# A change to a kernel

A Trainium2 kernel in raw Bass. Each change is traced through the code before it is run; then its result is given, and at the end why.

## The inputs

From the reference program:

~~~python
D_MODEL = 1024
BATCH = 1
SEQ = 256
DEPTH = 2
N_MEM = 256
EPS = 1e-6
NEG_INF = -1e30
Q_BLOCK = 128
DIFF_HEADS = 8
DIFF_QK_DIM = 64
DIFF_V_DIM = 2 * DIFF_QK_DIM
DIFF_QK_WIDTH = 2 * DIFF_HEADS * DIFF_QK_DIM
DIFF_WIDTH = DIFF_HEADS * DIFF_V_DIM
DIL_GROUPS = ((128, 1), (512, 4), (2048, 16))
N_DIL_GROUPS = len(DIL_GROUPS)
DIL_HEADS = 4
DIL_HEAD_DIM = 128
DIL_WIDTH = DIL_HEADS * DIL_HEAD_DIM
DIL_QKV_WIDTH = N_DIL_GROUPS * DIL_WIDTH
MEM_HEADS = 4
MEM_HEAD_DIM = 128
MEM_WIDTH = MEM_HEADS * MEM_HEAD_DIM
N_BRANCH = 3
REL_BUCKETS = 32
REL_MAX_DIST = 1024
N_BIAS_HEADS = DIFF_HEADS + N_DIL_GROUPS * DIL_HEADS
IN_SIZES = (DIFF_QK_WIDTH, DIFF_QK_WIDTH, DIFF_WIDTH, DIFF_WIDTH,
            DIL_QKV_WIDTH, DIL_QKV_WIDTH, DIL_QKV_WIDTH, DIL_WIDTH,
            MEM_WIDTH, MEM_WIDTH, N_BRANCH * D_MODEL)
N_IN = sum(IN_SIZES)
DEPTH_2 = 4
N_MIXERS = 3
HEAD_DIM = 64
RMS_EPS = 1e-6
SWA_Q_HEADS = D_MODEL // HEAD_DIM
SWA_KV_HEADS = SWA_Q_HEADS // 4
def setup_inputs(seed=0):
    out = dict(first_inputs(seed))
    for name, value in second_inputs(seed + 1).items():
        if name != "x":
            out[name + "_2"] = value
    return out
def setup_inputs(seed=0):
    import zlib
    import numpy as np
    out = dict(_drawn_inputs(seed))
    spreads = {}
    factors = {'g_norm': 3.313,
     'g_mem': 8.0,
     'swa_sinks_2': 8.0,
     'gla_b_gate_2': 5.036,
     'gla_head_norm_2': 5.271}
    for name, (base, spread) in spreads.items():
        noise = np.random.default_rng([zlib.crc32(name.encode()), seed]).standard_normal(out[name].shape)
        drawn = base * np.exp(spread * noise) if base else spread * noise
        out[name] = __import__('jax').numpy.asarray(drawn.astype(out[name].dtype))
    for name, factor in factors.items():
        out[name] = (out[name] * factor).astype(out[name].dtype)
    return out
~~~

## The kernel

This version passes the check below. Parts that the changes do not touch are left out, as marked.

~~~python
import math
from contextlib import ExitStack
import numpy as np
import concourse.bass as bass
from concourse import mybir
F32 = mybir.dt.float32
F32R = mybir.dt.float32r
ALU = mybir.AluOpType
ACT = mybir.ActivationFunctionType
AXX = mybir.AxisListType.X
P = 128
D = 1024
# ... lines 13 to 21 left out
LOOK = 4
# ... lines 23 to 34 left out
def constants():
# ... lines 36 to 39 left out
    oh = (bucket(rel)[None, :] == np.arange(32)[:, None]).astype(np.float32)
# ... lines 41 to 136 left out
        self.ps, self.S, self.W = ps, S, W
# ... lines 138 to 141 left out
        self.ps, self.S, self.W = s.ps[:, k, :], s.S[:, 520 * k:520 * k + 514], s.W[:, 768 * k:768 * k + 512]
        self.ps_free, self.S_free, self.W_free = s.ps_free, s.S_free, s.W_free
class TA:
    def __init__(self, hi, lo):
        self.hi, self.lo = hi, lo
        self.tok = [[[], []] for _ in range(8)]
        self.tok_hi = [[[], []] for _ in range(8)]
        self.free = [[] for _ in range(8)]
    def write(self, b0, nb, toks, ts=(0, 1), hi=None):
# ... lines 151 to 156 left out
    def waits(self, b0, nb):
        return [t for b in range(b0, b0 + nb) for t in self.free[b]]
class Sub:
    def __init__(self, A, b0):
        self.A, self.b0 = A, b0
# ... lines 162 to 164 left out
    def waits(self, b, n):
        return self.A.waits(self.b0 + b, n)
# ... lines 167 to 183 left out
class Memory:
    def __init__(self, nc, ctx, I, C, out):
        def sb(name, shape, dt=F32):
            return ctx.enter_context(nc.sbuf_tensor(name, shape, dt))
        self.I, self.C, self.out = I, C, out
# ... lines 189 to 191 left out
        self.X = sb("X", [P, 2, D])
# ... lines 193 to 206 left out
        self.rmem = sb("rmem", [P, 2])
# ... lines 208 to 210 left out
        self.S = [sb(f"S{j}", [P, 1040]) for j in range(2)]
# ... lines 212 to 216 left out
        self.scratch = nc.dram_tensor("bias_scratch", (20, P, 512), F32, kind="Internal").ap()
def cseg(w, r0, nk, segs):
    res, at = [], 0
# ... lines 220 to 225 left out
def layer1_pieces(I, l):
# ... lines 227 to 230 left out
    def mkv(l):
        for u in range(2):
            add(("mkv", l, u), I["w_mem_kv"][l], D, [(u * 512, 512)])
    if l == 0:
        mkv(0)
        mkv(1)
# ... lines 237 to 298 left out
def spread(main, extra, skip, end):
# ... lines 300 to 303 left out
    for i, m in enumerate(main):
# ... lines 305 to 321 left out
class Order:
    def __init__(self, M, tally, eng):
        self.M, self.e, self.at, self.up = M, Engine(eng), tally.at, tally.up
        self.HT, self.OT = TA(M.HTh, M.HTl), TA(M.OTh, M.OTl)
        self.slots = [Slot(M.AB[j], M.S[j], M.W[j]) for j in range(2)]
        for j, sl in enumerate(self.slots):
            sl.j = j
        self.gfree, self.gheld, self.gage = [[] for _ in range(4)], [False] * 4, [0] * 4
        self.pfree, self.pbusy = [[] for _ in range(NB)], [False] * NB
        self.smn, self.nid = 0, 0
        self.pend, self.live, self.place, self.age = [], [None] * 2, list(self.slots), 0
        self.stream = weight_stream(M.I)
        self.piece, self.half, self.halves, self.adaq, self.held, self.steps = 0, 0, [], [], 0, 0
# ... lines 335 to 341 stand in the diff
        self.later, self.rests, self.early, self.soon, self.seats = [], [], None, [], False
        self.seat, self.clk, self.loose = None, {"PE": 0, "DVE": 0, "ACT": 0}, []
        self.afree, self.aheld, self.bclk = [[] for _ in range(4)], [False] * 4, [0] * 8
    def h_none(self, *a):
        pass
    h_load = h_memset = h_piece = h_split = h_rest = h_ada = h_ada_sum = h_mm = h_mm1 = h_none
    h_copy = h_silu = h_tanh = h_gate = h_square = h_rstd = h_mean = h_pow = h_rows = h_none
    h_tr = h_affine = h_split_tr = h_cols = h_lam = h_btab = h_bias = h_addx = h_resid = h_none
    h_mod_T = h_xa = h_gu0 = h_gu0_tr = h_amod = h_narrow = h_rope = h_kvT = h_none
    h_gu = h_down = h_down1 = h_end = h_none
    h_diff = h_mem = h_dil = h_four = h_bring = h_w16 = h_sel = h_foxz = h_gla = h_mask = h_identr = h_fin = h_glaz = h_none
    def new(self, sem):
        self.nid += 1
        return sem, self.nid
    def gbank(self):
        if self.seats:
            g = min((self.bclk[g], self.gage[g], g) for g in range(4) if not self.gheld[g])[2]
            self.gage[g], self.bclk[g] = max(self.gage) + 1, max(self.bclk[g], self.clk["PE"]) + 0.7
            return g
        g = min((self.gage[g], g) for g in range(4) if not self.gheld[g])[1]
        self.gage[g] = max(self.gage) + 1
        return g
    def smc(self, n):
        if self.smn % SM + n > SM:
            self.smn += SM - self.smn % SM
        a = self.smn % SM
        self.smn += n
        return self.M.sm[:, a:a + n]
    def blk(self, n):
        return Blk(self, n)
    def mk_blk(self, n):
        def fits():
            return any(not any(self.pbusy[k:k + n]) for k in range(NB - n + 1)) and (
                self.pbusy.count(False) >= n + 2 or not self.busy())
        if self.seats and self.busy() and not fits():
            self.advance(lambda: fits() or not self.busy())
        return Blk(self, n)
    def busy(self):
        return bool(self.pend) or bool(self.loose) or any(x is not None for x in self.live)
    def spend(self, engine, us, ready=0):
# ... lines 382 to 385 left out
    def bank_free(self, b):
        return self.gfree[b] if b < 4 else self.afree[b - 4]
# ... lines 388 to 392 left out
    def hand_back(self, b, free, at):
        self.bclk[b] = at
        if b < 4:
            self.gfree[b], self.gheld[b] = free, False
# ... lines 397 to 407 left out
    def advance(self, done=None):
        while done is None or not done():
# ... lines 410 to 416 left out
            for u in [u for u in self.live if u is not None] + self.loose:
                engine, what, kc, us, after = u["ops"][u.s]
                if what in ("pv", "y") and not u["there"](what) or what == "tr" and u.kind == "bring" and not u["there"]():
                    continue
                at, bank = max(u["ends"][u.s if after < 0 else after] + (self.slack if engine == "PE" else 0.1), self.clk[engine]), None
# ... lines 422 to 449 left out
            {"four": self.four, "bring": self.bring, "gla": self.gla, "fin": self.fin, "mem": self.mem, "dil": self.dil,
# ... lines 451 to 520 left out
        self.soon = [x for x in self.soon if x[0] > 0]
# ... lines 522 to 525 left out
    def fetch(self):
# ... lines 527 to 541 left out
        elif kind == "w":
# ... lines 543 to 546 left out
            if self.early:
                self.early -= 1
# ... lines 549 to 561 left out
        done = ("ve_ada", p.ada)
# ... lines 563 to 575 left out
    def urgent(self):
        for k, (_, n, _) in enumerate(self.halves):
# ... lines 578 to 595 left out
    def rest(self):
        for p in self.rests:
            self.rest1(p)
        self.rests = []
    def refill(self, n=LOOK + 1):
        while len(self.halves) < n and self.held + len(self.halves) < NSPL and self.piece < len(self.stream):
            self.fetch()
    def take(self, key, ahead=True):
        if ahead:
            self.refill()
        elif not self.halves:
            self.refill(1)
# ... lines 608 to 614 left out
    def give(self, n, used):
        self.held -= 1
        self.spl_free[n % NSPL] = [used]
    def ada_sums(self, age=6):
        while self.adaq and self.steps - self.adaq[0][4] >= age and not all(self.gheld):
            l, u, b, acc, _ = self.adaq.pop(0)
            g = self.gbank()
            summed, m = ("pe_ada", (l, u)), ("ve_mod", (l, u))
            self.h_ada_sum(g, b, acc, self.gfree[g], summed, l, u, m)
            b.release([summed])
            self.gfree[g] = [m]
            if u == 11:
                self.h_amod(l, m, ("ve_mod", (l, "a")))
                self.modq.append(l)
    def mod_rows(self):
        l = self.modq.pop(0)
        g, b = self.gbank(), self.mk_blk(1)
        tr, have = self.new("pe_tr"), self.new("ac_tr")
        self.h_mod_T(g, b, l, self.gfree[g], ("ve_mod", (l, "a")), tr, have)
        self.gfree[g] = [have]
        self.mod_ev[l] = self.load("POOL", f"mod{l}", self.M.mrows[l], b.a[0:64, 0:P], [have])
        b.release([self.mod_ev[l]])
    def mod_row(self, l, c):
        while l not in self.mod_ev:
            if not self.modq:
                self.ada_sums(0)
            self.mod_rows()
        b, src = self.mk_blk(4), self.M.mrows[l, c:c + 8, :].rearrange("c p -> (c p)")
        b.tok = [self.load("POOL", f"mr{l}_{c}", b.a, src.unsqueeze(0).to_broadcast([P, D]), b.w + [self.mod_ev[l]])]
        return b
    def modulated(self, l, jn):
        return Norm(self, self.mod_row(l, 48 + 8 * jn), self.mod_row(l, 24 * jn))
    def gemm(self, A, b0, key, K, modes, evac):
        if self.seats:
            self.advance(lambda: self.gheld.count(False) > 2)
        gs, nk = [], K // P
        for _ in range(2):
            gs.append(self.gbank())
            self.gheld[gs[-1]] = True
        for kk in range(0, nk, 2):
            end = kk == nk - 2
            n, lo = self.take(key)
# ... lines 657 to 662 stand in the diff
            if kk == 2 and self.deferred:
                self.deferred.pop()()
            if kk % 4 == 2:
                if end:
                    for b in range(b0, b0 + nk):
                        A.free[b] = [used]
                    for g in range(modes == "TT", 2):
                        self.evacuate(gs[g], evac, g, used)
                self.ada_sums()
            if kk == 4 and self.modq:
                self.mod_rows()
            self.tick()
        return used
    def evacuate(self, b, evac, g, full):
        self.gfree[b], self.gheld[b], self.gage[b] = evac(g, self.M.GB[b], full), False, max(self.gage) + 1
        self.bclk[b] = max(self.clk["PE"] + 0.7, self.clk["ACT"])
    def ev_copy(self, blk):
        def f(g, ps, full):
            done = self.new("ac_ev")
            self.spend("ACT", 0.62, self.clk["PE"])
            self.h_copy(blk.a[:, g * 512:g * 512 + 512], ps[:, :], full, blk.w, done)
            blk.tok = blk.tok + [done]
            return [done]
        return f
# ... lines 687 to 691 left out
        done = self.new("ve_ev")
        self.spend("DVE", 0.7, self.spend("ACT", 0.62, self.clk["PE"]))
        self.h_silu(blk.a[:, g * 512:g * 512 + 512], ps[:, :], full, blk.w, self.new("ac_ev"), done)
        blk.tok = blk.tok + [done]
        return [done]
    def load(self, queue, name, dst, src, waits=()):
        ev = (name, "in")
        self.h_load(queue, ev, dst, src, waits)
        return ev
    def mean(self, t, N):
        q, done = self.smc(1), self.new("ve_n")
        self.h_mean(q, N.n4[:, 2 * t:2 * t + 1], N.n4[:, 2 * t + 1:2 * t + 2], N.sq[t], done)
        return q, done
    def rstd(self, q, have, r=None):
        r = self.smc(1) if r is None else r
        done = self.new("po_r")
        self.h_pow(q, r, have, done)
        return r, done
    def square(self, N, t, u, src, ready, tmp):
        done = self.new("ac_sq")
        self.h_square(tmp, src, ready, N.n4[:, 2 * t + u:2 * t + u + 1], done)
        N.sq[t].append(done)
        tmp.release([done])
    def times_gain(self, N, t, u, src, ready):
        if N.row[t] is None:
            N.row[t] = self.mk_blk(4)
        c, done = slice(u * 512, u * 512 + 512), self.new("ve_n")
        self.h_xa(N.row[t].a[:, c], src, N.A.a[:, c], ready, N.A.tok + N.row[t].w, done)
        N.row[t].tok = N.row[t].tok + [done]
    def row_gain(self, name, src, queue="POOL"):
        b = self.mk_blk(4)
        b.tok = [self.load(queue, name, b.a, src.unsqueeze(0).to_broadcast([P, D]), b.w)]
        return b
    def rstd_of(self, ss, n, mult, ready):
        ms, r = self.smc(n), self.smc(n)
        mean, done = self.new("ve_n"), self.new("po_r")
        self.h_rstd(ss, ms, r, n, mult, ready, mean, done)
        return r, done
    def tr4(self, src, ready):
        g, tr = self.gbank(), self.new("pe_tr")
        self.h_tr(g, src, ready, self.gfree[g], tr)
        return g, tr
    def affine(self, t, c, g, tr, scol, bcol, ctok, hn=False):
        tmp, have = self.mk_blk(2), self.new("ac_tr" if c else "ve_tr")
        self.h_affine(g, tmp, c, hn, scol, bcol, tr, ctok, have)
        self.gfree[g] = [have]
        return tmp, have
    def split_tr(self, t, c, g, dst, tmp, have, const=1.0):
        hi, lo = self.new("ac_tr"), self.new("ve_tr")
        src = (self.M.GB[g][:, :] if tmp is None else tmp.a).rearrange("p (k q) -> p k q", k=4)
        self.h_split_tr(dst.hi[:, 4 * c:4 * c + 4, t * P:t * P + P], dst.lo[:, 4 * c:4 * c + 4, t * P:t * P + P],
                        src, const if tmp is None else None, have, dst.waits(4 * c, 4), hi, lo)
        if tmp is None:
            self.gfree[g] = [lo]
        else:
            tmp.release([lo])
        dst.write(4 * c, 4, [lo], (t,), [hi])
    def to_T(self, src, ready, dst, scol=None, bcol=None, const=1.0, ctok=(), nk=8, hn=False):
        for t in range(2):
            for c in range(nk // 4):
# ... lines 752 to 755 left out
                self.split_tr(t, c, g, dst, tmp, have, const)
        return [tr]
    def turn(self, last, make, head):
        head.ahead = False
        self.early = 2
# ... lines 761 to 772 left out
        self.rest()
        self.early = None
# ... lines 775 to 779 left out
        for i in range(n):
            self.refill()
            head(1, i)
    def normed(self, N):
        def make(t):
            self.xtok[t] = N.nx[t] + N.sq[t]
            q, have = self.mean(t, N)
            self.rest()
            self.refill(4 + t)
# ... lines 789 to 791 left out
            row, done = N.row[t], [self.new("ve_n"), self.new("ve_n")]
            for c in range(2):
                w = slice(c * 512, c * 512 + 512)
                if N.B is None:
                    self.h_rows(row.a[:, w], self.M.X[:, t, w], r, N.A.a[:, w], ALU.mult, [tr] + N.nx[t] + N.A.tok + row.w,
                                done[c])
                else:
                    self.h_rows(row.a[:, w], row.a[:, w], r, N.B.a[:, w], ALU.add, [tr] + row.tok + N.B.tok, done[c])
# ... lines 800 to 803 left out
            def part(c):
# ... lines 805 to 807 left out
                return lambda: self.split_tr(t, c, g, self.HT, None, tr)
            return part
        return make
    def apart(self, A, key, evac):
        return Apart(self, A, key, evac)
# ... lines 813 to 820 stand in the diff
        zero = self.new("ve_set")
        self.h_memset(vr, 0.0, zero)
        rows = ((0, 64, I["norm_gain_2"].rearrange("l j (a p) -> (l j a) p", p=P)),
                (64, 72, I["c_2"].rearrange("l (a p) -> (l a) p", p=P)),
                (72, 74, I["gla_head_norm_2"].rearrange("l (a p) -> (l a) p", p=P)))
        for r0, r1, src in rows:
            tvr = ("vr", r0)
            self.h_load("SP", tvr, vr[r0:r1, :], src, [zero])
# ... lines 829 to 838 stand in the diff
        ohb = self.mk_blk(4)
        rbb = self.mk_blk(3)
        oh, dmk, rbt = ohb.a[0:32, 0:512], ohb.a[0:20, 512:1024], rbb.a[0:32, 0:20]
        toh = self.load("POOL", "oh", oh, C["onehot"])
        tdm = self.load("POOL", "dm", dmk, C["dilmask"])
        trb = self.load("POOL", "rb", rbt, I["rel_bias"])
        self.tconst = self.new("ve_set")
        self.h_memset(M.ones[:, :], 1.0, self.new("ve_set"))
        self.h_memset(M.mhalf[:, :], -0.5, self.tconst)
        self.tid, self.tidr = tid, self.new("ac_set")
        self.h_identr(tid, self.tidr)
# ... lines 850 to 884 stand in the diff
        if n and "bias" not in u.kw:
            if len(self.bias_at) < n:
                return False
            self.get_bias(u)
        return True
    def no_bias(self, u, free):
        for r, _ in u["bias"]:
            self.bias_free[r] = free
# ... lines 893 to 903 left out
    def diff(self, u, what, kc, b):
# ... lines 905 to 908 left out
        elif what == "max":
            u["nm"], u["su"], u["rc"], u["r1"] = self.smc(4), self.smc(4), self.smc(4), self.smc(2)
            u["ss"], u["rs2"] = self.smc(2), self.smc(2)
# ... lines 912 to 934 left out
    def mem(self, u, what, kc, b):
        sl, B, h = u["sl"], u["B"], u["h"]
        self.grasp(u, what, kc, b)
        if what == "max":
            u["nm"], u["su"], u["nm2"], u["rc"] = (self.smc(2) for _ in range(4))
# ... lines 940 to 961 left out
    def dil(self, u, what, kc, b):
        sl, B, h = u["sl"], u["B"], u["h"]
        self.grasp(u, what, kc, b)
        if what == "max":
            u["nm"], u["su"], u["rc"] = self.smc(1), self.smc(1), self.smc(1)
# ... lines 967 to 1016 left out
    def fin(self, u, what, kc, b):
        end = u["ends"][-1]
        if what == "pv":
            u["b"]["pv", 0] = b
            self.hold(b)
            u["ss"], u["rs2"] = self.smc(2), self.smc(2)
# ... lines 1023 to 1028 left out
        elif what == "y":
            self.hand_back(u["b"]["pv", 0], [u.ev("ve", "y")], end)
            out = u["out"]
            out["ready"].append(u.ev("ve", "y"))
            if len(out["ready"]) == 2:
                ops = [("PE", "tr", 0, 0.5, 0), ("ACT", "hi", 0, 0.9, 1), ("DVE", "lo", 0, 0.9, 2)]
                for t in range(2):
# ... lines 1036 to 1063 stand in the diff
                self.split_tr(t, c, g, self.OT, None, tr)
                if t and c:
                    memb.release([tr])
            return f
        self.soon += [[1 + 2 * t + c, mem1(t, c)] for t in range(2) for c in range(2)]
        self.mkvb[0]["v"] = self.mk_blk(4)
        self.gemm(self.HT, 0, ("mkv", 0, 1), D, "TT", self.ev_copy(self.mkvb[0]["v"]))
        make = self.normed(N)
        part = [make(0), make(1)]
        self.soon += [[1 + 2 * t + c, lambda t=t, c=c: part[t](c)()] for t in range(2) for c in range(2)]
        B = [self.mk_blk(4), self.mk_blk(4)]
        self.gemm(self.OT, 0, ("mkv", 1, 0), D, "FF", self.ev_copy(B[0]))
        self.gemm(self.OT, 0, ("mkv", 1, 1), D, "TT", self.ev_copy(B[1]))
        return B
    def layer1_head(self, l):
        b4 = self.mk_blk(4)
        return b4, self.apart(self.HT, ("dil", l, 0, 3), self.ev_copy(b4))
    def layer1(self, l):
        M, I = self.M, self.M.I
        HT, OT, gemm = self.HT, self.OT, self.gemm
        if l == 0:
            self.xtok = [[self.tx], [self.tx]]
# ... lines 1086 to 1090 left out
            self.parked = [self.load("POOL", f"kv{i}", M.kvs[i], b.a, b.tok) for i, b in enumerate(kv1)]
            for i, b in enumerate(kv1):
                b.release([self.parked[i]])
        else:
            b4 = self.b4
            self.mkvb = [{"k": self.mk_blk(4), "v": self.mk_blk(4)}]
            for i, b in enumerate(self.mkvb[0].values()):
                b.tok = [self.load("POOL", f"kvb{i}", b.a, M.kvs[i], b.w + [self.parked[i]])]
        B = self.mkvb[0]
# ... lines 1100 to 1107 stand in the diff
        ops = [("PE", "lg", 0, 0.95, -1), ("DVE", "max", 0, 0.9, -1), ("ACT", "exp", 0, 1.0, -1), ("DVE", "w", 0, 0.9, -1),
               ("PE", "tr", 0, 0.5, -1), ("ACT", "cp", 0, 0.62, -1), ("PE", "pv", 0, 0.9, -1), ("DVE", "o", 0, 0.45, -1)] + tail
        for h in range(4):
            self.pend.append(self.queue("mem", ("mem", l, h), ops, self.clk["PE"] + 0.7, h=h, B=B, st=st,
                                        there=lambda what: True))
        sts = [st]
        for pr in range(2):
            b1 = self.mk_blk(4)
            gemm(HT, 0, ("dil", l, pr, 0), D, "FF", self.ev_copy(b1))
            b2 = self.mk_blk(4)
            gemm(HT, 0, ("dil", l, pr, 1), D, "FF", self.ev_copy(b2))
            b3 = self.mk_blk(4)
            gemm(HT, 0, ("dil", l, pr, 2), D, "FF", self.ev_copy(b3))
            if pr:
                b4 = self.mk_blk(4)
                gemm(HT, 0, ("dil", l, pr, 3), D, "TT", self.ev_copy(b4))
            b5 = self.mk_blk(4)
            copy5, silu5 = self.ev_copy(b5), self.ev_silu(b5)
            gemm(HT, 0, ("dil", l, pr, 4), D, "TF",
# ... lines 1127 to 1144 left out
        for hf in range(2):
            vb = self.mk_blk(4)
            gemm(HT, 0, ("diff", l, hf, 2), D, "TT", self.ev_copy(vb))
            gb = self.mk_blk(4)
            gemm(HT, 0, ("diff", l, hf, 3), D, "TT", self.ev_silu(gb))
            kb = self.mk_blk(4)
            gemm(HT, 0, ("diff", l, hf, 1), D, "FF", self.ev_copy(kb))
            qb = self.mk_blk(4)
            gemm(HT, 0, ("diff", l, hf, 0), D, "FF", self.ev_copy(qb))
# ... lines 1154 to 1163 left out
        def gate_of(i, u):
# ... lines 1165 to 1171 left out
            gemm(HT, 0, ("gate", l, i, u), D, "TT", ev)
            return gb
        def y_of(key, b0, K, u, gb, first):
# ... lines 1175 to 1190 left out
            gemm(OT, b0, key, K, "TT", ev)
# ... lines 1192 to 1204 left out
        N = Norm(self, self.row_gain("gn1", I["g_norm"][1]) if l == 0 else None)
        def resid(u):
            return lambda t, ps, full: self.residual(None, u, t, ps[:, :], full, N, l == 0 and u * t == 1)
        def merge(t):
            self.refill(4 + t)
            self.rest()
            def part(c):
# ... lines 1212 to 1214 left out
                return lambda: self.split_tr(t, c, g, HT, None, tr, 0.5)
            return part
        self.turn(ya.both(), merge, self.apart(HT, ("wo", l, 0), resid(0)))
# ... lines 1218 to 1242 left out
    def residual(self, gb, u, t, ps, full, N, late=False):
# ... lines 1244 to 1262 left out
        M, j = self.M, l // 3
# ... lines 1264 to 1347 left out
        src = wb.a[:, 0:P].rearrange("p (c n) -> p c n", n=16)
# ... lines 1349 to 1363 left out
        M, V, R, st = self.M, [self.glaV, None], [None, None], {"n": [0, 0]}
# ... lines 1365 to 1375 left out
        self.gfree[g] = [("ve_gla", 0)]
# ... lines 1377 to 1437 left out
        M, vb, st = self.M, [self.foxv, None], {"t": [], "n": [0, 0]}
# ... lines 1439 to 1445 left out
        self.gfree[g] = [("ve_fox", 0)]
# ... lines 1447 to 1460 left out
        done = []
# ... lines 1462 to 1495 left out
    def out_proj(self, l, end):
# ... lines 1497 to 1517 left out
        N = self.modulated(l, 1)
# ... lines 1519 to 1543 left out
    def ffn_head(self, l):
# ... lines 1545 to 1553 left out
        return self.apart(self.HT, ("gu", l, 0), ev)
    def ffn(self, l):
        M, OT = self.M, self.OT
        acc_free = self.slots[0].ps_free + self.slots[1].ps_free
        act, made = self.ffn0
        def act_T():
            g, tr = self.gbank(), self.new("pe_tr")
            self.h_gu0_tr(g, act, made, self.gfree[g], tr)
# ... lines 1562 to 1565 left out
            self.gfree[g] = [lo]
            OT.write(0, 2, [lo])
        self.deferred.append(act_T)
        def down(v):
            b0 = 2 * (v % 4)
            for kc in range(2):
                n, lo = self.take(("dn", l, v))
                used = ("pe_w", n)
                self.h_down(b0 + kc, n % NSPL, lo, acc_free if v == 0 and kc == 0 else [], v == 0 and kc == 0, used)
                self.give(n, used)
                OT.free[b0 + kc] = [used]
        for v in range(1, 11):
            b0 = 2 * (v % 4)
            tmp = self.mk_blk(4)
            keep = {}
            def ev(g, ps, full):
# ... lines 1582 to 1586 left out
                self.h_gu(1, ps[:, :], full, tmp, None, keep["g"], u, (b0, OT.waits(b0, 2)), hi, lo, v == 10)
                OT.write(b0, 2, [lo])
                keep["r"] = [lo]
                return [u]
            self.gemm(self.HT, 0, ("gu", l, v), D, "FF", ev)
# ... lines 1592 to 1594 left out
            if v == 7 and l in (0, 1):
                w = M.I[("gla_w_in_2", "fox_w_in_2")[l]][0][:, 3072:3088]
                self.narrow_load(w, ("w16a", "w16b")[l])
                if l == 1:
                    self.selb = self.mk_blk(1)
                    self.tsel = self.load("POOL", "sel", self.selb.a[:, 0:16], M.C["foxsel"], self.selb.w)
# ... lines 1601 to 1605 left out
            if v == 8:
                N = self.modulated(l + 1, 0) if l < 3 else Norm(self, self.row_gain("fn", M.I["final_norm_2"]))
# ... lines 1608 to 1639 left out
        stored = []
        for t in range(2):
            for f in last[0] if t == 0 else last[1] + last[2]:
                f()
            for u, d in enumerate(self.final_norm(t, N, N.A, lambda u: yb.a[:, t * D + u * 512:t * D + u * 512 + 512])):
                stored.append(self.load("SP", f"out{t}{u}", M.out[0][t * P:t * P + P, u * 512:u * 512 + 512],
                                        yb.a[:, t * D + u * 512:t * D + u * 512 + 512], [d]))
        return stored
    def run(self):
        M = self.M
        self.setup()
        for l in range(2):
            self.layer1(l)
        for l in range(4):
            end = (self.swa_layer, self.gla_layer, self.fox_layer)[l % 3](l)
# ... lines 1655 to 1661 stand in the diff
    def both(self):
        return [[lambda t=t, i=i: self(t, i) for i in ks] for t, ks in ((0, range(4)), (1, range(3)), (1, (3,)))]
    def __call__(self, t, i):
        o = self.o
        if t == 0:
            self.ns.append(o.take(self.key, self.ahead))
        if i == 0:
            if o.seats:
                o.advance(lambda: o.gheld.count(False) > 1)
            self.g = o.gbank()
            o.gheld[self.g] = True
        n, lo = self.ns[i]
        done = (("pe_first", "pe_w")[t], n)
        o.h_mm1(self.A, 2 * i, n % NSPL, lo, t, self.g, i == 0, i == 3, o.gfree[self.g], done)
        o.spend("PE", 1.36)
        if t:
# ... lines 1678 to 1680 left out
            if o.seats:
                o.refill()
# ... lines 1683 to 1685 left out
class Blk:
# ... lines 1687 to 1695 left out
        self.tok = []
    def release(self, toks):
        for j in range(self.k, self.k + self.n):
            self.o.pbusy[j] = False
            self.o.pfree[j] = list(toks)
class Norm:
    def __init__(self, o, A, B=None):
        self.n4, self.A, self.B, self.nx, self.sq, self.row = o.smc(4), A, B, [[], []], [[], []], [None, None]
class Seat:
    def __init__(self, o):
        a = o.M.bias_t[:, :, :].rearrange("p r c -> p (r c)")
        self.S, self.W = a[:, 0:1024], a[:, 1024:2304]
        self.S_free = self.W_free = [x for r in o.bias_free for x in r]
class TensorE(Order):
# ... lines 1710 to 1713 left out
    def h_mm(self, A, kb, s, lo, modes, gs, start, end, free, used, first):
        e, M = self.e, self.M
# ... lines 1716 to 1719 left out
        if modes == "TT":
# ... lines 1721 to 1732 left out
            mm.then_inc(*self.up(used))
# ... lines 1734 to 1751 left out
        mm.then_inc(*self.up(used))
    def h_mm1(self, A, kb, s, lo, t, g, start, end, free, done):
        e, M = self.e, self.M
# ... lines 1755 to 1769 left out
        e, M = self.e, self.M
# ... lines 1771 to 1778 left out
        e, M = self.e, self.M
# ... lines 1780 to 1785 left out
        e, M = self.e, self.M
# ... lines 1787 to 1793 left out
    def h_cols(self, g, g2, vr, ab, ready, trs, tcols, tadb, th, tanh, tc8):
        e, M = self.e, self.M
        for t in ready:
            e.wait_ge(*self.at(t))
        e.transpose(M.GB[g][:, 0:P], vr, M.ident[:, :])
        for i in range(2):
            mm = e.transpose(M.GB[g2][:, 96 * i:96 * i + 96], ab[i].a[0:96, 0:P], M.ident[0:96, 0:96])
        mm.then_inc(*self.up(trs))
    def h_btab(self, g, rbt, oh, dmk, btb, ready, tdm, mm, done):
        e, M = self.e, self.M
        for t in ready:
            e.wait_ge(*self.at(t))
        e.matmul(M.GB[g][0:20, :], rbt, oh, True, True).then_inc(*self.up(mm))
    def h_mod_T(self, g, b, l, free, ready, tr, have):
        e, M = self.e, self.M
# ... lines 1809 to 1812 left out
        e, M = self.e, self.M
# ... lines 1814 to 1821 left out
        e, M = self.e, self.M
# ... lines 1823 to 1828 left out
    def h_narrow(self, g, lo, free, full):
        e, M, HT = self.e, self.M, self.HT
# ... lines 1831 to 1840 left out
        e, M = self.e, self.M
# ... lines 1842 to 1857 left out
        e, M = self.e, self.M
# ... lines 1859 to 1863 left out
    def h_down(self, b, s, lo, free, start, used):
        e, M, OT = self.e, self.M, self.OT
# ... lines 1866 to 1872 left out
        mm.then_inc(*self.up(used))
    def h_down1(self, t, ns, b, s, lo, end, done):
        e, M, OT = self.e, self.M, self.OT
# ... lines 1876 to 1883 left out
        e, M, sl, j = self.e, self.M, u["sl"], u["h"] % 4
# ... lines 1885 to 1916 left out
        e, M, sl, h, B = self.e, self.M, u["sl"], u["h"], u["B"]
# ... lines 1918 to 1944 left out
        e, M, sl, hh, B = self.e, self.M, u["sl"], u["h"], u["B"]
# ... lines 1946 to 1974 left out
    def h_four(self, u, what, kc):
        e, M, sl, t = self.e, self.M, u["sl"], u["t"]
        K = (t + 1) * P
# ... lines 1978 to 2021 left out
            mm = e.transpose(self.bank_ps(b)[:, k * P:k * P + P], u["src"][:, k * P:k * P + P], self.M.ident[:, :])
        mm.then_inc(*self.up(u.ev("pe", "tr")))
    def h_gla(self, u, what):
        e, M, sl, h, t = self.e, self.M, u["sl"], u["h"], u["t"]
# ... lines 2026 to 2062 left out
class ScalarE(Order):
# ... lines 2064 to 2093 left out
    def h_cols(self, g, g2, vr, ab, ready, trs, tcols, tadb, th, tanh, tc8):
        e = self.e
        e.wait_ge(*self.at(tcols))
        e.activation(th, self.M.cols[:, COL["c"]:COL["c"] + 8], ACT.Tanh, scale=0.5).then_inc(*self.up(tanh))
    def h_lam(self, lamb, rbb, lm, tlam, summed, expd, done):
        e = self.e
        e.wait_ge(*self.at(summed))
        e.activation(lm, lm, ACT.Exp).then_inc(*self.up(expd))
# ... lines 2102 to 2117 left out
        e.activation(hi_ap, src, ACT.Copy, scale=1.0 if const is None else const).then_inc(*self.up(hi))
# ... lines 2119 to 2152 left out
        e, M = self.e, self.M
# ... lines 2154 to 2168 left out
    def h_gu(self, part, ps, full, tmp, tanh, gated, u, dst, hi, lo, end):
# ... lines 2170 to 2176 left out
        b0, free = dst
# ... lines 2178 to 2238 left out
    def h_identr(self, tid, done):
        self.e.wait_ge(*self.at(tid))
# ... lines 2241 to 2245 left out
    def h_four(self, u, what, kc):
        e, M, sl, t = self.e, self.M, u["sl"], u["t"]
        K = (t + 1) * P
# ... lines 2249 to 2263 left out
    def h_bring(self, u, what):
# ... lines 2265 to 2267 left out
        src = self.bank_ps(u["b"]["tr", 0]).rearrange("p (n c) -> p n c", n=4)
# ... lines 2269 to 2273 left out
        else:
# ... lines 2275 to 2280 left out
            e.wait_ge(*self.at(self.tcols))
# ... lines 2282 to 2307 left out
class VectorE(Order):
# ... lines 2309 to 2313 left out
        e, M = self.e, self.M
        e.wait_ge(*self.at(hi))
        e.tensor_tensor(M.wlo[:, s], src, M.whi[:, s].bitcast(F32), ALU.subtract).then_inc(*self.up(lo))
    def h_ada(self, rw, k, acc, ld, done):
        e, c8 = self.e, self.M.c8
        e.wait_ge(*self.at(ld))
        e.wait_ge(*self.at(self.tc8))
# ... lines 2321 to 2332 left out
    def h_ada_sum(self, g, b, acc, free, summed, l, u, done):
        e, M = self.e, self.M
        e.wait_ge(*self.at(summed))
        e.wait_ge(*self.at(self.tadb))
# ... lines 2337 to 2363 left out
    def h_rows(self, out, src, r, other, op, waits, done):
        e = self.e
        for t in waits:
            e.wait_ge(*self.at(t))
        e.scalar_tensor_tensor(out, src, r, other, ALU.mult, op).then_inc(*self.up(done))
# ... lines 2369 to 2372 left out
    def h_cols(self, g, g2, vr, ab, ready, trs, tcols, tadb, th, tanh, tc8):
        e, M = self.e, self.M
        ccol = M.cols[:, COL["c"]:COL["c"] + 8]
        e.wait_ge(*self.at(trs))
        e.tensor_copy(M.cols[:, :], M.GB[g][:, 0:80]).then_inc(*self.up(tcols))
        e.tensor_copy(M.adb[:, :], M.GB[g2][:, 0:192]).then_inc(*self.up(tadb))
        e.wait_ge(*self.at(tanh))
        e.scalar_tensor_tensor(th, th, 1.0, ccol, ALU.add, ALU.mult).then_inc(*self.up(("ve_set", "th")))
        e.wait_ge(*self.at(("ve_set", "th")))
        e.tensor_scalar(M.c8[:, :], th, 0.5, None, ALU.mult).then_inc(*self.up(tc8))
    def h_lam(self, lamb, rbb, lm, tlam, summed, expd, done):
        e, nlam = self.e, self.M.nlam
        lprod = lamb.a.rearrange("p (l a b) -> p l a b", l=2, a=4)
        pr = rbb.a[:, 64:320].rearrange("p (l c b) -> p l c b", l=2, c=2)
        lm2 = lm.rearrange("p (l c) -> p l c", c=2)
        e.wait_ge(*self.at(tlam))
        e.tensor_tensor(pr, lprod[:, :, 0::2, :], lprod[:, :, 1::2, :], ALU.mult).then_inc(*self.up(("ve_set", "l0")))
        e.wait_ge(*self.at(("ve_set", "l0")))
        e.tensor_reduce(lm, pr.rearrange("p l c b -> p (l c) b"), ALU.add).then_inc(*self.up(summed))
        e.wait_ge(*self.at(expd))
        e.tensor_tensor(nlam[:, :], lm2[:, :, 1], lm2[:, :, 0], ALU.subtract).then_inc(*self.up(("ve_set", "l1")))
        e.wait_ge(*self.at(("ve_set", "l1")))
        for l in range(2):
            op = e.tensor_scalar(nlam[:, l:l + 1], nlam[:, l:l + 1], -LAM_INIT[l], None, ALU.add)
        op.then_inc(*self.up(done))
    def h_btab(self, g, rbt, oh, dmk, btb, ready, tdm, mm, done):
        e, M = self.e, self.M
        e.wait_ge(*self.at(mm))
        e.wait_ge(*self.at(tdm))
        for t in btb.w:
            e.wait_ge(*self.at(t))
        e.tensor_tensor(btb.a[0:20, :], M.GB[g][0:20, :], dmk, ALU.add).then_inc(*self.up(done))
# ... lines 2405 to 2407 left out
        e, M = self.e, self.M
# ... lines 2409 to 2441 left out
    def h_amod(self, l, summed, done):
        e, M = self.e, self.M
        e.wait_ge(*self.at(summed))
        e.wait_ge(*self.at(self.tcols))
# ... lines 2446 to 2465 left out
        e, M = self.e, self.M
# ... lines 2467 to 2474 left out
        e, M, la, tmp = self.e, self.M, F["la"], F["tmp"]
# ... lines 2476 to 2496 left out
        e, M = self.e, self.M
# ... lines 2498 to 2537 left out
    def h_gu(self, part, ps, full, tmp, tanh, gated, u, dst, hi, lo, end):
# ... lines 2539 to 2549 left out
        if end:
            b0 = dst[0]
# ... lines 2552 to 2556 left out
        e, M, sl, l, j = self.e, self.M, u["sl"], u["l"], u["h"] % 4
        S = sl.S[:, 0:1024].rearrange("p (m t k) -> p m t k", t=2, m=2)
# ... lines 2559 to 2630 left out
        e, M, sl, hh, B = self.e, self.M, u["sl"], u["h"], u["B"]
# ... lines 2632 to 2658 left out
    def h_four(self, u, what, kc):
        e, M, sl, t = self.e, self.M, u["sl"], u["t"]
        K = (t + 1) * P
# ... lines 2662 to 2688 left out
    def h_bring(self, u, what):
# ... lines 2690 to 2692 left out
        src = self.bank_ps(u["b"]["tr", 0]).rearrange("p (n c) -> p n c", n=4)
        ot = slice(4 * u["u"], 4 * u["u"] + 4), slice(t * P, t * P + P)
# ... lines 2695 to 2704 left out
    def h_gla(self, u, what):
# ... lines 2706 to 2709 left out
        if what == "k":
            for x in [u.ev("ac", "e")] + u["k"].tok + sl.W_free + u["first"]:
                e.wait_ge(*self.at(x))
            op = e.tensor_tensor(KE[:, 0:7, :], S8[:, 0:7, :], k.unsqueeze(1).to_broadcast([P, 7, P]), ALU.mult)
# ... lines 2714 to 2716 left out
        elif what == "q":
# ... lines 2718 to 2720 left out
            e.tensor_tensor(S8[:, 0:n, :], S8[:, 0:n, :], q.unsqueeze(1).to_broadcast([P, n, P]),
# ... lines 2722 to 2747 left out
class GpSimdE(Order):
    def h_load(self, queue, ev, dst, src, waits):
        if queue != "POOL":
# ... lines 2751 to 2753 left out
        self.e.dma_start(dst, src).then_inc(*self.up(ev, 16))
# ... lines 2755 to 2771 left out
    def h_bias(self, r, src, scr, free, ev):
        e = self.e
        e.wait_ge(*self.at(scr))
        for t in free:
            e.wait_ge(*self.at(t))
        e.dma_start(self.M.bias_t[:, r, :], src).then_inc(*self.up(ev, 16))
    def h_rope(self, ps, t, dst, nh, tmp, cb, full, trp, free, read, done):
        e = self.e
        e.wait_ge(*self.at(read))
        e.tensor_tensor(dst, dst, tmp.a[:, 0:nh * 64], ALU.add).then_inc(*self.up(done))
    def h_gu(self, part, ps, full, tmp, tanh, gated, u, dst, hi, lo, end):
# ... lines 2783 to 2785 left out
        b0, free = dst
        e.wait_ge(*self.at(hi))
        e.tensor_tensor(OT.lo[:, b0:b0 + 2, :].rearrange("p a c -> p (a c)"), tmp.a[:, 512:1024],
                        OT.hi[:, b0:b0 + 2, :].rearrange("p a c -> p (a c)").bitcast(F32),
                        ALU.subtract).then_inc(*self.up(lo))
class SyncE(Order):
    def h_load(self, queue, ev, dst, src, waits):
        if queue != "SP":
# ... lines 2794 to 2796 left out
        self.e.dma_start(dst, src).then_inc(*self.up(ev, 16))
    def h_piece(self, r, segs, i, free):
        for t in free:
            self.e.wait_ge(*self.at(t))
        for n, (at, width, src) in enumerate(segs):
# ... lines 2802 to 2808 stand in the diff
        M = Memory(nc, ctx, I, C, out)
        tally = Tally(nc, ctx)
        tally.begin(False)
        for engine in (TensorE, ScalarE, VectorE, GpSimdE, SyncE):
            engine(M, tally, None).run()
# ... lines 2814 to 2820 left out
_INS = ['x', 'mem', 'g_norm', 'w_in', 'diff_lambda', 'w_mem_kv', 'g_mem', 'w_br_diff', 'w_br_dil', 'w_br_mem',
# ... lines 2822 to 2844 left out
~~~

## The check

Each version is built for the chip and then run in the instruction-level simulator with its race detector on. The run must end, and the outputs must be finite and agree with the reference within bounds. A version can fail by a data race, a semaphore race, a deadlock, NaN or inf, wrong values, a read of memory that it has not written, or a refusal by the build. The simulator fills memory that was never written with NaN and refuses most reads of bytes that still belong to an earlier tile.

## Change 1, to the kernel above

~~~diff
--- before.py
+++ after.py
@@ -335,7 +335,7 @@
         self.raw_free, self.todo, self.freed, self.landed = [[] for _ in range(NRAW)], [], [-9] * NRAW, -9
         self.spl_free = [[] for _ in range(NSPL)]
         self.acc = None
-        self.modq, self.mod_ev, self.deferred, self.scr = [], {}, [], []
+        self.modq, self.mod_ev, self.deferred, self.scr, self.step = [], {}, [], {}, None
         self.bias_free, self.bias_at = [[] for _ in range(6)], list(range(6))
         self.w16_free = []
         self.mkvb = []
@@ -657,6 +657,7 @@
             used, first = ("pe_w", n), ("pe_first", n)
             self.h_mm(A, b0 + kk, n % NSPL, lo, modes, gs, kk == 0, end, [self.gfree[g] for g in gs], used, first)
             self.give(n, used)
+            self.step = used
             self.spend("PE", 2.75)
             if end and modes == "TT":
                 self.evacuate(gs[0], evac, 0, first)
@@ -813,8 +814,8 @@
     def setup(self):
         M, I, C = self.M, self.M.I, self.M.C
         self.memb = memb = self.mk_blk(8)
-        self.tmem = self.load("SP", "mem0", memb.a.rearrange("p (t d) -> p t d", t=2),
-                              I["mem"][0].rearrange("(t p) d -> p t d", p=P))
+        self.tmem = [self.load("SP", f"mem{t}", memb.a[:, t * D:t * D + D], I["mem"][0][t * P:t * P + P, :]) for t in range(2)]
+        self.gm = [self.row_gain("gm0", I["g_mem"][0], "SP"), None]
         vrows = self.mk_blk(1)
         vr = vrows.a[:, 0:P]
         tid = self.load("SP", "id", M.ident[:, :], C["ident"])
@@ -829,10 +830,6 @@
         ab = [self.mk_blk(1), self.mk_blk(1)]
         abv = I["ada_b_2"].rearrange("l (a p) -> (l a) p", p=P)
         tab = [self.load("SP", f"ab{i}", ab[i].a[0:96, 0:P], abv[96 * i:96 * i + 96, :]) for i in range(2)]
-        self.tx = self.load("SP", "x", M.X[:, :, :], I["x"][0].rearrange("(t p) d -> p t d", p=P))
-        self.gm = [self.row_gain("gm0", I["g_mem"][0], "SP"), None]
-        self.gn = self.row_gain("gn0", I["g_norm"][0], "SP")
-        self.gm[1] = self.row_gain("gm1", I["g_mem"][1])
         lamb = self.mk_blk(2)
         tlam = self.load("POOL", "lam", lamb.a,
                          I["diff_lambda"].rearrange("l a b -> (l a b)").unsqueeze(0).to_broadcast([P, 512]))
@@ -850,35 +847,46 @@
         N = Norm(self, None)
         for t in range(2):
             for u in range(2):
-                self.square(N, t, u, memb.a[:, t * D + u * 512:t * D + u * 512 + 512], self.tmem, self.mk_blk(2))
+                self.square(N, t, u, memb.a[:, t * D + u * 512:t * D + u * 512 + 512], self.tmem[t], self.mk_blk(2))
         self.trmem = [self.rstd(*self.mean(t, N), r=M.rmem[:, t:t + 1])[1] for t in range(2)]
-        g, g2 = self.gbank(), self.gbank()
-        trs, self.tcols, self.tadb, self.tc8 = self.new("pe_tr"), self.new("ve_set"), self.new("ve_set"), self.new("ve_set")
-        self.h_cols(g, g2, vr, ab, [tid, tvr] + tab, trs, self.tcols, self.tadb, self.smc(8), self.new("ac_set"), self.tc8)
-        self.gfree[g], self.gfree[g2] = [self.tcols], [self.tadb]
-        vrows.release([trs])
-        for b in ab:
-            b.release([trs])
-        self.tnlam = self.new("ve_set")
-        self.h_lam(lamb, rbb, self.smc(4), tlam, self.new("ve_set"), self.new("ac_set"), self.tnlam)
-        lamb.release([self.tnlam])
-        g = self.gbank()
-        self.btb = self.mk_blk(2)
-        mm, self.tbt = self.new("pe_tr"), self.new("ve_set")
-        self.h_btab(g, rbt, oh, dmk, self.btb, [toh, trb], tdm, mm, self.tbt)
-        self.gfree[g] = [self.tbt]
-        for b in (ohb, rbb):
-            b.release([self.tbt, mm, self.tnlam])
-    def write_scratch(self, after):
-        self.scr.append(self.load("POOL", "scr", self.M.scratch,
-                                  self.btb.a[0:20, :].unsqueeze(1).to_broadcast([20, P, 512]), [self.tbt, after]))
+        self.early = 0
+        self.refill(2)
+        self.tx = self.load("SP", "x", M.X[:, :, :], I["x"][0].rearrange("(t p) d -> p t d", p=P))
+        self.gm[1] = self.row_gain("gm1", I["g_mem"][1], "SP")
+        self.gn = self.row_gain("gn0", I["g_norm"][0], "SP")
+        def columns():
+            g, g2 = self.gbank(), self.gbank()
+            trs, self.tcols, self.tadb, self.tc8 = self.new("pe_tr"), self.new("ve_set"), self.new("ve_set"), self.new("ve_set")
+            self.h_cols(g, g2, vr, ab, [tid, tvr] + tab, trs, self.tcols, self.tadb, self.smc(8), self.new("ac_set"), self.tc8)
+            self.gfree[g], self.gfree[g2] = [self.tcols], [self.tadb]
+            vrows.release([trs])
+            for b in ab:
+                b.release([trs])
+        def table():
+            self.tnlam = self.new("ve_set")
+            self.h_lam(lamb, rbb, self.smc(4), tlam, self.new("ve_set"), self.new("ac_set"), self.tnlam)
+            lamb.release([self.tnlam])
+            g = self.gbank()
+            self.btb = self.mk_blk(2)
+            mm, self.tbt = self.new("pe_tr"), self.new("ve_set")
+            self.h_btab(g, rbt, oh, dmk, self.btb, [toh, trb], tdm, mm, self.tbt)
+            self.gfree[g] = [self.tbt]
+            for b in (ohb, rbb):
+                b.release([self.tbt, mm, self.tnlam])
+        self.small = [columns, table]
+    def write_scratch(self, k):
+        h = (8, 12, 16, 0, 4)[k]
+        self.scr[h // 4] = self.load("POOL", f"scr{k}", self.M.scratch[h:h + 4],
+                                     self.btb.a[h:h + 4, :].unsqueeze(1).to_broadcast([4, P, 512]), [self.tbt, self.step])
+        if k == 4:
+            self.btb.release(list(self.scr.values()))
     def get_bias(self, u):
         u["bias"] = []
         for i, h in enumerate([u["h"]] if u.kind == "diff" else [8 + gi * 4 + u["h"] for gi in range(3)]):
             r = self.bias_at.pop(0)
             src = bass.AP(self.M.scratch.tensor, h * P * 512 + 127, [[511, P], [1, 384]])
             ev = (f"bias{r}", (u.name, i))
-            self.h_bias(r, src, self.scr[0], self.bias_free[r], ev)
+            self.h_bias(r, src, self.scr[h // 4], self.bias_free[r], ev)
             u["bias"].append((r, ev))
     def biased(self, u):
         n = {"diff": 1, "dil": 3}.get(u.kind, 0)
@@ -1036,28 +1044,33 @@
                     self.loose.append(self.queue("bring", u.name + ("o", t), ops, end, next=None, ready=out["ready"],
                                                  src=out["R"].a[:, t * 512:t * 512 + 512], t=t, u=out["u"], st=out["st"], blk=None,
                                                  scol=self.M.cols[:, COL["head"]:COL["head"] + 2]))
-    def mem_rows(self, src, dst, gm, ready):
-        done = [[self.new("ve_n"), self.new("ve_n")] for t in range(2)]
-        for t in range(2):
-            for c in range(2):
-                w = slice(t * D + c * 512, t * D + c * 512 + 512)
-                self.h_rows(dst[:, w], src[:, w], self.M.rmem[:, t:t + 1], gm.a[:, c * 512:c * 512 + 512], ALU.mult,
-                            [self.trmem[t]] + ready + gm.tok, done[t][c])
-        gm.release([done[1][1]])
+    def mem_rows(self, t, src, dst, gm, ready):
+        done = [self.new("ve_n"), self.new("ve_n")]
+        for c in range(2):
+            w = slice(t * D + c * 512, t * D + c * 512 + 512)
+            self.h_rows(dst[:, w], src[:, w], self.M.rmem[:, t:t + 1], gm.a[:, c * 512:c * 512 + 512], ALU.mult,
+                        [self.trmem[t]] + ready + gm.tok, done[c])
+        if t:
+            gm.release([done[1]])
         return done
     def mem_kv(self):
         memb, b0 = self.memb, self.mk_blk(8)
-        d0 = self.mem_rows(memb.a, b0.a, self.gm[0], [self.tmem] + b0.w)
+        d0 = [self.mem_rows(t, memb.a, b0.a, self.gm[0], [self.tmem[t]] + b0.w) for t in range(2)]
         b0.release(self.to_T(lambda t: b0.a[:, t * D:t * D + D], [[[x] for x in d] for d in d0], self.HT))
-        d1 = self.mem_rows(memb.a, memb.a, self.gm[1], [d0[1][1]])
-        N = Norm(self, self.gn)
-        for t in range(2):
+        self.rest()
+        self.early = None
+        N, d1 = Norm(self, self.gn), [None, None]
+        def rows1(t):
+            d1[t] = self.mem_rows(t, memb.a, memb.a, self.gm[1], [d0[t][1]])
+        def squares(t):
             for u in range(2):
                 self.square(N, t, u, self.M.X[:, t, u * 512:u * 512 + 512], self.tx, self.mk_blk(2))
             N.nx[t].append(self.tx)
+        self.soon += [[1, self.small[0]], [2, self.small[1]], [2, lambda: rows1(0)], [3, lambda: rows1(1)],
+                      [3, lambda: squares(0)], [4, lambda: squares(1)]]
+        self.soon += [[at, lambda k=k: self.write_scratch(k)] for k, at in enumerate((4, 8, 12, 24, 32))]
         self.mkvb = [{"k": self.mk_blk(4)}]
-        used = self.gemm(self.HT, 0, ("mkv", 0, 0), D, "FF", self.ev_copy(self.mkvb[0]["k"]))
-        self.write_scratch(used)
+        self.gemm(self.HT, 0, ("mkv", 0, 0), D, "FF", self.ev_copy(self.mkvb[0]["k"]))
         def mem1(t, c):
             def f():
                 g, tr = self.tr4(memb.a[:, t * D + c * 512:t * D + c * 512 + 512], [d1[t][c]])
@@ -1100,8 +1113,6 @@
         self.sit((4, 6), 1, False, 0.7)
         B["q"], B["g"], B["lg"] = self.mk_blk(4), self.mk_blk(4), 0
         gemm(HT, 0, ("mq", l), D, "FF", self.ev_copy(B["q"]))
-        if l == 0:
-            self.btb.release(self.scr)
         gemm(HT, 0, ("mg", l), D, "FF", self.ev_silu(B["g"]))
         st = {"n": 0}
         tail = [("ACT", "hi", 0, 0.4, -1), ("DVE", "lo", 0, 0.45, -1)]
@@ -1655,7 +1666,7 @@
             self.out_proj(l, end)
             stored = self.ffn(l)
         assert self.piece == len(self.stream) and not self.halves
-        self.h_end(stored, self.scr[0])
+        self.h_end(stored, list(self.scr.values()))
 class Apart:
     def __init__(self, o, A, key, evac):
         self.o, self.A, self.key, self.evac, self.steps, self.ns, self.g, self.ahead = o, A, key, evac, 4, [], None, True
@@ -2802,7 +2813,7 @@
             dst = self.M.raw[:, r].rearrange("p c n -> p (c n)") if at == "dn" else self.M.raw[:, r, :, at:at + width]
             self.e.dma_start(dst, src).then_inc(*self.up((f"raw{r}", (i, n)), 16))
     def h_end(self, stored, scr):
-        for t in stored + [scr]:
+        for t in stored + scr:
             self.e.wait_ge(*self.at(t))
 def program(nc, I, C, out):
     with ExitStack() as ctx:
~~~

### Trace

1. The hunks in order.
- State: `scr` becomes a dict and `step` starts as None.
- `gemm`: `self.step = used` is set after each `h_mm`.
- `setup`, loads: `mem` is split into two SP loads (`mem0`, `mem1`). `gm0` moves up. `x`, `gm1` and `gn0` move after the squares and after `self.refill(2)`.
- `setup`, rest: the `h_cols`, `h_lam` and `h_btab` work becomes the closures `columns` and `table`. `write_scratch(k)` writes four heads each, and `get_bias` waits on `scr[h // 4]`.
- `mem_rows` works per t. `mem_kv` queues closures on `self.soon`.
- The `btb` release moves out of `layer1`, and `h_end` takes a list.

2. Split `mem` load. For t=0 it writes `memb.a[:, 0:1024]` from rows 0..127; for t=1 it writes columns 1024..2047 from rows 128..255. This is the old "(t p) d -> p t d" layout. Each load has its own name, so the two transfers in flight do not share a count. The Trainium skill says two DMAs in flight on one semaphore can fill each other's count, and separate names avoid that. The squares for t wait on `self.tmem[t]`, and the first `mem_rows` gets `[self.tmem[t]] + b0.w`. Every printed reader has its load.

3. Identity. `h_cols` waited on `tid` on TensorE before any transpose, and now it runs after `to_T` in `mem_kv`. Can the first `tr4` read `M.ident` before its load lands? `h_tr`'s waits are left out. What stands between: `h_identr` on ScalarE does `self.e.wait_ge(*self.at(tid))`, and it is called in `setup` right before `N = Norm(self, None)` and the squares. The squares follow on ScalarE's queue and raise `ac_sq`. The mean takes `N.sq[t]`, `h_pow` takes the mean, `h_rows` waits on `self.trmem[t]`, and the transposes wait on those rows. So the landing of `ident` precedes every transpose through a chain of waits, and `mhalf` and `ones` are set earlier too.

4. Producers of `tcols`, `tadb`, `tc8` and `tnlam`. These names now exist only once `columns` or `table` has run. Who reads them earlier? `h_ada` reads `self.tc8`, `h_ada_sum` reads `self.tadb` and `h_amod` reads `self.tcols`. An `ada` piece fetched by `refill(2)`, or by the first `take`, would need the name too soon. The stream begins with the pieces of four `mkv` units, and the extras are placed by `spread(main, extra, skip, end)`, whose body is left out. With LOOK=4 the lookahead is five halves. A `K=1024` gemm consumes four halves, and four `mkv` gemms consume sixteen. The first `take` therefore reaches only the fifth `mkv` piece. The deciding placement is not printed, and no printed line puts an `ada` piece that early.

5. Ticks in the first gemm. `nk`=8, so kk is 0, 2, 4, 6 and there are four ticks. For these ticks `soon` holds 1: `columns`; 2: `table` and rows1(0); 3: rows1(1) and squares(0); 4: squares(1) and write_scratch(0). The later `mem1` entries are appended after that gemm and read `d1[t][c]` only when called, by which time both rows1 calls have run, given one count per tick. `make(0)` runs after the second gemm, so `N.sq` and `N.nx` are filled.

6. Banks at tick 1. The gemm holds two of four banks, and `columns` calls `gbank()` twice, taking the other two. It sets `gfree` to `tcols` and `tadb`. Would `h_cols` overwrite a bank still being read by `split_tr` from `to_T`? `h_cols` takes no `gfree` argument; its TensorE waits are only `ready`. Before, these were the first uses of banks. Now the banks were used by `tr4` in `to_T`, with `self.gfree[g] = [lo]` after the ScalarE and VectorE reads. Which banks: `to_T` for the first memory makes 2·2=4 transposes, taking all four banks in age order. The gemm then takes the two oldest, and `columns` takes the two youngest, the t=1 banks. Are those reads ordered before the transposes in `h_cols`? The gemm's `h_mm` at kk=0 precedes `h_cols` on TensorE and reads `HT` blocks 0 and 1.

7. Following that. Blocks 0..3 come from c=0 and 4..7 from c=1, each with t=0 and t=1. Block 0 for t=1 waits for the `lo` of (t=1, c=0). The kk=0 step touches only blocks 0 and 1, so c=1, t=1 (the fourth bank) is not needed until kk=4. The `lo` of (1,1) is the last VectorE split, while `h_cols` issues after kk=0. So the fourth bank's `hi` and `lo` reads are not covered by HT waits unless `h_mm` waits on more than its own block. Its `tok` is per block ("self.tok = [[[], []] for _ in range(8)]").

8. Other covers for that bank. `ready` is `[tid, tvr] + tab`, all SP loads of early `setup`, independent of the splits. The gemm's own `gfree` list is for its two banks, last read by (0,0) and (0,1). `h_cols` writes `M.GB[g][:, 0:P]` and `M.GB[g2][:, 0:96]` and so on, over the bank that ScalarE and VectorE may still be reading. Bank order before `to_T`: `gage` is all 0, so banks run 0,1,2,3; the gemm takes 0,1; `columns` takes 2,3. Bank 2 is (1,0), covered by kk=0. Bank 3 is (1,1), open. The Trainium skill says two engines on one bank and quadrant at once raise a collision, so it is an ordering hazard even apart from bytes.

9. `h_btab` has the same form: `ready` is `[toh, trb]` with no `gfree`. At tick 2 it takes the oldest unheld bank, 2, whose last reader is `tcols` on VectorE. TensorE has not waited on `tcols` there: kk=2 needs blocks 2 and 3, covered by `lo` events older than that copy. The matmul into bank 2 rows 0..19 can overlap `tensor_copy(M.cols, M.GB[g][:, 0:80])`. Nothing printed orders them.

10. Scratch. k=0..4 gives h=8,12,16,0,4 and keys 2,3,4,0,1. A read for head h spans h·65536+127 up to +65407, inside its own head. `dil` units start well past tick 12, so their keys exist. `tbt` is set at tick 2, before k=0 at tick 4.

11. Weighing. The splits, the rows and the scratch close. The unclosed places are `h_cols` on bank 3 and `h_btab` on bank 2, which take a bank without its `gfree`. These were harmless while they were the first users in `setup`. The forecast is a PSUM race, certain from the absence of ordering rather than from timing.

Verdict before the run: it fails with a data race (chance of passing: 12 in 100).

### Result

The version failed with a data race.

~~~text
PsumBankConflict: PSUM bank conflict (core 0): PE WRITE(G2) and the earlier DVE READ(G2) both use PSUM bank 2, partitions 0-31, and nothing orders them: the earlier instruction is DVE instruction #19 and engine PE is only synchronized with DVE instructions through #15.
Prior Instruction I-17619 : DVE TensorCopy wait:S[s_pe_tr]>=5 out=[dt.float32@cols_set:[[80, 128], [1, 80]]] in=[dt.float32@G2_set:[[512, 128], [1, 80]]]  update:S[s_ve_set]++1
Current Instruction I-134 :  PE Matmult wait:S[s_rb]>=16 out=[dt.float32@G2_set:[[512, 20], [1, 512]]] in=[dt.float32@pool_set+3072:[[11264, 32], [1, 512]], dt.float32@pool_set+9216:[[11264, 32], [1, 20]]] start_tensor_calc=True stop_tensor_calc=True tile_size=(32, 32) tile_position=(0, 0)  update:S[s_pe_tr]++1
~~~

## Trying a fix

Step 9 found it: PE's write to `G2` is the matmul of `h_btab`, and DVE instruction #19, waiting for `s_pe_tr` at 5, is the `M.cols` copy. PE knows DVE only through #15. Both calls that take banks without `gfree` need those tokens in `ready`.

~~~diff
--- before.py
+++ after.py
@@ -858,5 +858,6 @@
             g, g2 = self.gbank(), self.gbank()
             trs, self.tcols, self.tadb, self.tc8 = self.new("pe_tr"), self.new("ve_set"), self.new("ve_set"), self.new("ve_set")
-            self.h_cols(g, g2, vr, ab, [tid, tvr] + tab, trs, self.tcols, self.tadb, self.smc(8), self.new("ac_set"), self.tc8)
+            self.h_cols(g, g2, vr, ab, [tid, tvr] + tab + self.gfree[g] + self.gfree[g2], trs, self.tcols, self.tadb,
+                        self.smc(8), self.new("ac_set"), self.tc8)
             self.gfree[g], self.gfree[g2] = [self.tcols], [self.tadb]
             vrows.release([trs])
@@ -870,5 +871,5 @@
             self.btb = self.mk_blk(2)
             mm, self.tbt = self.new("pe_tr"), self.new("ve_set")
-            self.h_btab(g, rbt, oh, dmk, self.btb, [toh, trb], tdm, mm, self.tbt)
+            self.h_btab(g, rbt, oh, dmk, self.btb, [toh, trb] + self.gfree[g], tdm, mm, self.tbt)
             self.gfree[g] = [self.tbt]
             for b in (ohb, rbb):
~~~

TensorE now waits for `tcols` before the table matmul, and for the last readers of both banks before the transposes. Each awaited VectorE operation needs only TensorE work already issued, so no cycle appears; `ready` is read by TensorE alone in the printed handlers. A second fault may still hide in the later closures, in reuse of the `smc` columns or in the split scratch stores, whose printed waits look complete. Passing is more likely than not. Chance of passing: 77 in 100.

The patched version passed the check.

The passing run confirms that the added tokens order the uses of `G2`; it was not run on a chip. The patch cures the fault and keeps the whole change. It gives up the overlap of the table matmul with the `cols` copy. The cause's "Both calls" that "need those tokens" is too strong: the failing run reported nothing at the earlier `h_cols`. That hunk likely states an order already present, and neither hunk was run alone.

## Why change 1 failed

The deciding rule is in the code: `gbank` chooses a bank but waits for nothing, so its caller must pass that bank's `gfree` to the writing engine unless that engine is already ordered after the bank's last use. In the earlier `setup` both calls took banks that nothing had used before, so leaving `gfree` out did no harm.

The Trainium skill's PSUM page says that a TensorE write overlapping a VectorE read in one bank and quadrant raises an error and mostly gives the reader wrong data, so on a chip the kernel can go wrong; whether the two overlap in time there was not run.

The trace in hindsight. Step 9 decided it and holds.

Step 8 is false in "Bank 3 is (1,1), open", and step 11 repeats it as certain. `h_cols` precedes `h_btab` on TensorE and the reported copy depends on its transposes, yet the first conflict is at bank 2. In that run bank 3 was therefore ordered, likely through the weight half's `lo`: `self.rest()` now follows `to_T`, and VectorE is FIFO; the body of `rest1` and the waits of `h_mm` are left out.

Step 4 rested on the unprinted `spread`, step 10 on unprinted unit starts; the passing run settles both for the simulator.

To carry over. When setup work that takes PSUM banks is moved behind other bank users, check that every `gbank()` caller passes that bank's `gfree` to the writing engine, or that another wait of that engine already covers the bank's last use. A call that was safe only as first user loses its protection.
